# A change to a kernel

A Trainium2 kernel in raw Bass. Each change is traced through the code before it is run; then its result is given, and at the end why.

## The inputs

From the reference program:

~~~python
D_MODEL = 1024
BATCH = 1
SEQ = 2048
DEPTH = 2
RET_HEADS = 4
RET_QK_DIM = 64
RET_V_DIM = 128
RET_CHUNK = 128
MLA_HEADS = 4
MLA_Q_RANK = 384
MLA_KV_RANK = 256
MLA_NOPE_DIM = 128
MLA_ROPE_DIM = 64
MLA_V_DIM = 128
ATTN_BLOCK = 128
ROPE_DIM = 64
ROPE_BASE = 10000.0
CONV_WIDTH = D_MODEL
CONV_KERNEL = 31
EPS = 1e-6
RET_WIDTH = RET_HEADS * RET_V_DIM
MLA_WIDTH = MLA_HEADS * MLA_V_DIM
MIX_WIDTH = RET_WIDTH + MLA_WIDTH
EV_SPLITS = (RET_HEADS * RET_QK_DIM, RET_HEADS * RET_QK_DIM, RET_WIDTH, RET_WIDTH,
             MLA_Q_RANK, MLA_KV_RANK, MLA_ROPE_DIM, MLA_WIDTH)
EV_IN_WIDTH = 2 * RET_HEADS * RET_QK_DIM + 2 * RET_WIDTH + MLA_Q_RANK + MLA_KV_RANK + MLA_ROPE_DIM + MLA_WIDTH
OD_IN_WIDTH = 3 * CONV_WIDTH
N_EVEN = (DEPTH + 1) // 2
N_ODD = DEPTH // 2
kernel_name = 'hybrid_retention_mla_conformer_encoder'
~~~

The reference program's inputs, by name, type and shape:

~~~text
x: float32 [1, 2048, 1024]
c: float32 [1, 1024]
positions: int32 [1, 2048]
ada_w: float32 [2, 1024, 3072]
ada_b: float32 [2, 3072]
pre_g: float32 [2, 1024]
post_g: float32 [2, 1024]
ev_w_in: float32 [1, 1024, 2752]
ev_dec_f: float32 [1, 4]
ev_dec_b: float32 [1, 4]
ev_q_norm_g: float32 [1, 384]
ev_w_uq: float32 [1, 384, 768]
ev_kv_norm_g: float32 [1, 256]
ev_w_ukv: float32 [1, 256, 1024]
ev_w_out: float32 [1, 1024, 1024]
od_w_in: float32 [1, 1024, 3072]
od_b_in: float32 [1, 3072]
od_dw_w: float32 [1, 31, 1024]
od_dw_b: float32 [1, 1024]
od_ln_g: float32 [1, 1024]
od_ln_b: float32 [1, 1024]
od_w_out: float32 [1, 1024, 1024]
~~~

## The kernel

This version passes the check below. Parts that the changes do not touch are left out, as marked.

~~~python
import math
from contextlib import ExitStack
import concourse.bass as bass
from concourse import mybir
F32 = mybir.dt.float32
F32R = mybir.dt.float32r
I32 = mybir.dt.int32
ALU = mybir.AluOpType
ACT = mybir.ActivationFunctionType
AX = mybir.AxisListType
P = 128
D = 1024
S = 2048
NT = S // P
KD = D // P
# ... lines 16 to 19 left out
NOPE, ROPE = 128, 64
# ... lines 21 to 23 left out
RET_COLS = 2 * H * DK + 2 * H * DV
MLA_COLS = QR + KVR + ROPE + H * DV
SCALE = float(NOPE + ROPE) ** -0.5
BANK = 512
C_ID, C_ONE, C_FWD, C_BWD, C_IDX, C_FREQ = 0, P, 2 * P, 3 * P, 4 * P, 4 * P + 4
C_END = C_FREQ + HALF
K_C, K_ADAB, K_PRE, K_LNG, K_LNB = 0, KD, 7 * KD, 9 * KD, 10 * KD
K_ODD, O_DWB, O_BIN, O_END = 11 * KD, TAPS, TAPS + 1, TAPS + 4
K_QG = K_ODD + KD * O_END
K_KVG = K_QG + QR // P
# ... lines 34 to 42 left out
def lined_up(at):
    return at + (RESIDUE - at) % LINE
class Room:
    def __init__(self, nc, *spans):
        self.nc = nc
        self.spans = [list(x) for x in spans]
    def take(self, name, shape, dt=F32):
        size = 4 * math.prod(shape[1:])
        for span in self.spans:
            at = lined_up(span[0]) if size >= LINE else (span[0] + 31) // 32 * 32
            if at + size <= span[1]:
                span[0] = at + size
                return self.nc.alloc_sbuf_tensor_at(name, shape, dt, offset=at)
        raise ValueError(f"no room for {name}: {self.spans}")
# ... lines 57 to 60 left out
def counters(nc, ctx):
    taken = []
    def end():
        nc.clear_and_free_semaphores(taken)
        nc.all_engine_barrier()
    def sem(name):
        taken.append(nc.alloc_semaphore(name=name))
        return taken[-1]
    ctx.callback(end)
    return sem
def open_store(nc, ctx, early):
    st = Store()
    def sb(name, shape, dt=F32):
        return ctx.enter_context(nc.sbuf_tensor(name, shape, dt))
    def sb_early(name, shape, dt=F32):
        return early.enter_context(nc.sbuf_tensor(name, shape, dt))
    st.const = sb("const", [P, C_FWD])
    st.cols = sb("cols", [P, K_END])
    st.silu_c = sb("silu_c", [P, KD])
    st.gain = sb("gain", [P, 2, KD])
    st.shift = sb("shift", [P, 2, KD])
    st.gate = [sb("gate0", [P, D])]
    st.q_w = sb("q_w", [P, H, 2])
    st.k_w = sb("k_w", [P, H, 2])
    st.c_w = sb("c_w", [P, 2, H])
    st.held = ctx.enter_context(nc.semaphore("held"))
    st.neg_half = sb("neg_half", [P, 8])
    st.tail = sb("tail", [P, 8])
    st.lg = sb("lg", [P, 2 * H])
    st.early_at = nc.sbuf_base
    st.cos = sb_early("cos", [P, NT, HALF])
    st.sin = sb_early("sin", [P, NT, HALF])
    st.table = sb_early("table", [P, C_END - C_FWD])
    st.decay = sb_early("decay", [P, H, P])
# ... lines 95 to 97 left out
    st.h_t = dram("h_t", [NT, P, D])
    st.ret_pack = dram("ret_pack", [NT, P, RP_END])
    st.mix = dram("mix", [S, D])
    st.q_t = dram("q_t", [H, P, S])
    st.k_t = dram("k_t", [H, P, S])
    st.qr_t = dram("qr_t", [H, ROPE, S])
    st.v = dram("v", [S, H * DV])
    st.mla_gate = dram("mla_gate", [S, H * DV])
    st.x1 = dram("x1", [S, D])
    st.conv = dram("conv", [KD, P, S])
    st.odd_gate = dram("odd_gate", [KD, P, S])
    return st
def setup(nc, st, const, cols, row, positions, turning, ada_w, layer, w, w_hi, w_lo, w_raw, w_in, xt, x_pieces, xn, ps_h, spare):
    with ExitStack() as ctx:
# ... lines 112 to 118 stand in the diff
        ang, turns_i, turns, red, bit = turning
        low = sb("low", [P, 2 * H])
# ... lines 121 to 127 left out
        ada = sb("ada", [P, NW, 2 * D])
# ... lines 129 to 131 left out
        sq = xn[:]
        ssq, ms, rstd = [[sb(f"{n}_x{i}", [P, 1]) for i in range(2)] for n in ("ssq", "ms", "rstd")]
# ... lines 134 to 137 left out
        x_ahead = [sem(f"x_ahead{i}") for i in range(2)]
        ada_in = [sem(f"ada_in{i}") for i in range(NW)]
# ... lines 140 to 153 left out
        sq_done = sem("sq_done")
        ms_done = sem("ms_done")
        rstd_done = sem("rstd_done")
        xn_done = sem("xn_done0")
        x0_turned = sem("x0_turned")
        w0_in = [sem(f"w0_in{k}") for k in range(KD // 2)]
# ... lines 160 to 164 left out
        def place(k):
            return k if k < NW else k - NW + NPE
        @block.sync
        def _(sp):
# ... lines 169 to 173 left out
            sp.dma_start(xt[:, 0, :], x_pieces[0]).then_inc(x_ahead[0], 16)
            def load_w(j, k, arrived):
# ... lines 176 to 187 stand in the diff
        @block.scalar
        def _(act):
# ... lines 190 to 192 left out
            act.activation(tiny[:, 1, :], tiny[:, 0, :], ACT.Exp, scale=-1.0).then_inc(a_step, 1)
            act.wait_ge(x_ahead[0], 16)
            act.activation(sq, xt[:, 0, :], ACT.Square, accum_out=ssq[0][:]).then_inc(sq_done, 1)
            act.wait_ge(rstd_done, 1)
            act.activation(xn[:], xt[:, 0, :], ACT.Copy, scale=rstd[0][:]).then_inc(xn_done, 1)
            act.wait_ge(e_ready, 1)
# ... lines 199 to 216 stand in the diff
            def norm(i):
                pool.wait_ge(sq_done, i + 1)
                pool.tensor_scalar(ms[i][:], ssq[i][:], 1.0 / D, EPS, ALU.mult, ALU.add).then_inc(ms_done, 1)
                pool.wait_ge(ms_done, i + 2)
                pool.tensor_tensor(rstd[i][:], ms[i][:], st.neg_half[:, 0:1], ALU.pow).then_inc(rstd_done, 1)
            norm(0)
# ... lines 223 to 233 left out
            for i, c in enumerate((-0.0019350051879882812, -3.0199159819e-07)):
                pool.wait_ge(red_step, 2 + i)
# ... lines 236 to 241 stand in the diff
            pool.wait_ge(bit_ready, 4)
# ... lines 243 to 249 stand in the diff
            pe.matmul(dec_ps[:, 0:2 * H], ones[0:1, :], dec_row[:],
                      start=True, stop=True).then_inc(dec_done, 1)
            pe.wait_ge(xn_done, 1)
            for k in range(KD):
                mm = pe.transpose(ps_h[k // 4][:, (k % 4) * P:(k % 4 + 1) * P], xn[:, k * P:(k + 1) * P], ident)
            mm.then_inc(x0_turned, 1)
            pe.wait_ge(c_ready, 1)
            for k in range(NPE):
                pe.wait_ge(ada_in[k], 16)
                for m in range(2 * KD):
                    mm = pe.matmul(mod_ps[:, m * NPE + k:m * NPE + k + 1], ada[:, k, m * P:(m + 1) * P], st.silu_c[:, k:k + 1],
                                   start=True, stop=True)
            mm.then_inc(mod_first, 1)
            pe.wait_ge(mod_sum, KD - NPE)
# ... lines 264 to 268 left out
        def _(dve):
# ... lines 270 to 313 left out
            for k in range(NPE, KD):
                dve.wait_ge(ada_in[place(k)], 16 if k < NW else 32)
                if k == NPE:
                    ins = dve.tensor_scalar(acc_ps[:], ada[:, k, :], st.silu_c[:, k:k + 1], None, ALU.mult)
                else:
                    dve.wait_ge(mod_sum, k - NPE)
                    ins = dve.scalar_tensor_tensor(acc if k == KD - 1 else acc_ps[:], ada[:, place(k), :],
# ... lines 321 to 330 stand in the diff
                dve.wait_ge(mod_turned, m + 1)
                ins = dve.tensor_reduce(mods[:, 4 * m:4 * m + 4], acc_ps[:, m * BANK:(m + 1) * BANK].rearrange("p (a b) -> p a b", b=P),
# ... lines 333 to 335 left out
            b0 = K_ADAB + layer * 3 * KD
            dve.tensor_tensor(st.shift[:, layer, :], mods[:, 0:KD], st.cols[:, b0:b0 + KD], ALU.add)
# ... lines 338 to 343 stand in the diff
            return ctx.enter_context(nc.sbuf_tensor(name, shape, dt))
        sem = counters(nc, ctx)
        ssq = sb("ssq", [P, 2])
        ms = sb("ms", [P, 2])
        rstd = sb("rstd", [P, 2])
# ... lines 349 to 356 left out
        def bank(name):
            return ctx.enter_context(nc.psum_tensor(name, [P, BANK], F32))
# ... lines 359 to 439 left out
            def norm(t, s, pair):
                if not (isinstance(t, int) and t < 2):
                    act.wait_ge(x_in[s], 16 * pair)
                act.activation(xn[:], xt[:, s, :], ACT.Square, accum_out=ssq[:, s:s + 1]).then_inc(ss_ready, 1)
                act.wait_ge(rstd_ready, t + 1)
                act.wait_ge(h_turned, t)
                act.activation(xn[:], xt[:, s, :], ACT.Copy, scale=rstd[:, s:s + 1]).then_inc(xn_ready, 1)
# ... lines 447 to 682 left out
def project_mla(nc, st, w_in, w_uq, w_ukv, first_raw, h_hi, h_lo, pack, in_raw, kr_keep, early, k_in, q_in, begun):
    with ExitStack() as ctx:
        def sb(name, shape, dt=F32):
            return ctx.enter_context(nc.sbuf_tensor(name, shape, dt))
        sem = counters(nc, ctx)
# ... lines 688 to 706 left out
        ssq = sb("ssq2", [P, 2])
        ms = sb("ms2", [P, 2])
        rstd = sb("rstd2", [P, 2])
        cn = sb("cn", [P, QR + KVR])
        kr = sb("kr", [P, 2, HALF])
        ct_hi, ct_lo, kn, qn, turned = in_raw
# ... lines 713 to 717 left out
        def bank(name):
            return ctx.enter_context(nc.psum_tensor(name, [P, BANK], F32))
# ... lines 720 to 771 left out
        turned_stored, rows_stored = begun.turned_stored, begun.rows_stored
        ident = st.const[:, C_ID:C_ID + P]
        tail_view = w_in.rearrange("(k a p) n -> k p a n", p=P, a=2)
        uq_view = w_uq.rearrange("(k p) n -> p k n", p=P)
        ukv_view = w_ukv.rearrange("(k p) n -> p k n", p=P)
        row_tiles = {n: a.rearrange("(n p) d -> n p d", p=P) for n, a in
                     (("mix", st.mix), ("v", st.v), ("mg", st.mla_gate))}
# ... lines 779 to 784 stand in the diff
                tile(t, t % 2, t // 2)
            with eng.Fori(1, NT // 2 - 1) as j:
# ... lines 787 to 790 left out
        def _(sp):
# ... lines 792 to 798 left out
            def store_turned(t, s):
                hold(sp, st, tq_out, t + 1)
                hold(sp, st, tk_out, 2 * t + 2)
                for view, b, n in ((k_view, 4, 4), (q_view, 0, 4), (qr_view, 8, 2)):
                    src = turned[s][:, b * P:(b + n) * P]
                    sp.dma_start(view[t], src.rearrange("p (b t) -> p b t", b=n)).then_inc(turned_stored[s], 16)
            def first_group():
                sp.wait_ge(mix_ready, NT - 1)
                sp.wait_ge(fwd_done, NT - 1)
                for s in range(2):
                    sp.wait_ge(turned_stored[s], 48 * 6)
                (q, qr, *ks) = early
# ... lines 811 to 815 left out
            def tile(t, s, pair):
# ... lines 817 to 821 left out
                if not (isinstance(t, int) and t == 0):
                    store_turned(t - 1, 1 - s)
                for name, src, ready in (("mg", mg, mg_out), ("mix", mixr, mix_ready), ("v", v_sb, v_out)):
                    hold(sp, st, ready, t + 1)
                    dst = row_tiles[name][t]
                    sp.dma_start(dst[:, 0:H * DV], src[:]).then_inc(rows_stored, 16)
            for k in range(KD // 2):
                sp.dma_start(wi_raw[:, 2 * k:2 * k + 2, LORA:], tail_view[k][:, :, RET_COLS + LORA:RET_COLS + MLA_COLS])\
                  .then_inc(tail_in[k], 16)
# ... lines 831 to 837 stand in the diff
            def split_h(t, s):
                act.wait_ge(ht_in, 16 * (t - 1))
                act.wait_ge(mg_done, t)
                act.activation(h_hi[s][:], ht[:], ACT.Copy).then_inc(hi_ready, 1)
            def turns_out(t, s, pair):
                act.wait_ge(tk_done, t + 1)
                act.wait_ge(turned_stored[s], 48 * pair)
                act.activation(turned[s][:, 4 * P:8 * P], ps_tk[:], ACT.Copy).then_inc(tk_out, 1)
                act.wait_ge(tr_done, t + 1)
                act.activation(turned[s][:, 8 * P:10 * P], ps_tr[:, 0:2 * P], ACT.Copy)
                act.activation(kr_keep[s * ROPE:(s + 1) * ROPE, bass.ds(pair * P, P)], ps_tr[0:ROPE, 2 * P:3 * P], ACT.Copy)\
                   .then_inc(tk_out, 1)
            def tile(t, s, pair):
                act.wait_ge(cq_done, t + 1)
                act.activation(cn[:, 0:QR], ps_cq[:, 0:QR], ACT.Square, accum_out=ssq[:, 0:1]).then_inc(ss_ready, 1)
                act.wait_ge(ckv_done, t + 1)
                act.wait_ge(ss_ready, 2 * t + 1)
                act.activation(cn[:, QR:], ps_ckv[:, 0:KVR], ACT.Square, accum_out=ssq[:, 1:2]).then_inc(ss_ready, 1)
# ... lines 856 to 858 left out
                act.activation(cn[:, 0:QR], ps_cq[:, 0:QR], ACT.Copy, scale=rstd[:, 0:1])
                act.activation(kr[:].rearrange("p a f -> p (a f)"), ps_ckv[:, KVR:KVR + ROPE], ACT.Copy)
                act.activation(cn[:, QR:], ps_ckv[:, 0:KVR], ACT.Copy, scale=rstd[:, 1:2]).then_inc(cn_ready, 1)
# ... lines 862 to 874 left out
                ends = isinstance(t, int) and t == NT - 1
# ... lines 876 to 888 left out
            def split_up():
                act.wait_ge(ukv_in, 16)
                for k in range(KVR // P):
                    act.activation(ukv_hi[:, k, :], ukv_raw[:, k, :], ACT.Copy,
                                   scale=st.cols[:, K_KVG + k:K_KVG + k + 1]).then_inc(up_hi, 1)
                act.wait_ge(uq_in, 16)
                for k in range(QR // P):
                    act.activation(uq_hi[:, k, :], uq_raw[:, k, :], ACT.Copy,
                                   scale=st.cols[:, K_QG + k:K_QG + k + 1]).then_inc(up_hi, 1)
# ... lines 898 to 907 left out
        def _(pool):
            def tile(t, s, pair):
                hold(pool, st, ss_ready, 2 * t + 2)
                pool.tensor_scalar(ms[:, 0:1], ssq[:, 0:1], 1.0 / QR, EPS, ALU.mult, ALU.add)
                pool.tensor_scalar(ms[:, 1:2], ssq[:, 1:2], 1.0 / KVR, EPS, ALU.mult, ALU.add).then_inc(ms_ready, 1)
                hold(pool, st, ms_ready, t + 1)
                pool.tensor_tensor(rstd[:], ms[:], st.neg_half[:, 0:2], ALU.pow).then_inc(rstd_ready, 1)
# ... lines 915 to 918 left out
                ends = isinstance(t, int) and t == NT - 1
                if ends:
                    pool.wait_ge(mg_done, NT)
# ... lines 922 to 934 stand in the diff
                pool.wait_ge(tail_hi, k + 1)
                pool.tensor_tensor(wi_lo[:, *at], wi_raw[:, *at], wi_hi[:, *at].bitcast(F32), ALU.subtract).then_inc(mg_lo, 1)
            over_tiles(pool, tile)
        @block.vector
        def _(dve):
            def split_h(t, s):
                hold(dve, st, hi_ready, t + 1)
                dve.tensor_tensor(h_lo[s][:], ht[:], h_hi[s][:].bitcast(F32), ALU.subtract).then_inc(lo_ready, 1)
            def tile(t, s, pair):
# ... lines 944 to 979 left out
                ends = isinstance(t, int) and t == NT - 1
# ... lines 981 to 1135 left out
        src = kr_keep[a * ROPE:(a + 1) * ROPE, 2 * q * P:2 * (q + 1) * P].rearrange("p (n t) -> p n t", t=P)
# ... lines 1137 to 1140 left out
        src = kr_keep[a * ROPE:(a + 1) * ROPE, 2 * q * P:2 * (q + 1) * P].rearrange("p (n t) -> p n t", t=P)
        dve.wait_ge(begun.kr_hi, 4 * q + 2 * a + 2)
        high = kr_rows(tensor, rows, q, a).bitcast(F32)
# ... lines 1144 to 1148 left out
def k_low(pool, begun, k_st, q):
    c = slice(q * BANK, (q + 1) * BANK)
    pool.wait_ge(begun.khi_done, q + 1)
    pool.tensor_tensor(begun.k_lo[:, c], k_st[:], begun.k_hi[:, c].bitcast(F32), ALU.subtract).then_inc(begun.klo_done, 1)
# ... lines 1153 to 1168 left out
        return nc.alloc_sbuf_tensor_at(name, [P, n], F32R, offset=offset)
    def sem(name):
        return ctx.enter_context(nc.semaphore(name))
# ... lines 1172 to 1176 left out
        sem(n) for n in ("khi_done", "klo_done", "kr_hi", "kr_ready", "rot_hi", "rot_ready", "qhi_done", "qlo_first")]
    f.turned_stored = [sem(f"turned_stored{i}") for i in range(2)]
    f.rows_stored = sem("rows_stored")
    return f
def attention(nc, st, ada_w, acc, kr_keep, early_at, early, k_in, q_in, begun, w_out, w_raw, w_lo, mix, mix_in, xt, x, x_in, out_stored):
    with ExitStack() as ctx:
        def sb(name, shape, dt=F32):
            return ctx.enter_context(nc.sbuf_tensor(name, shape, dt))
        sem = counters(nc, ctx)
# ... lines 1186 to 1200 left out
        w_hi = nc.alloc_sbuf_tensor_at("wo_hi", [P, KD, D], F32R, offset=w_hi_at)
# ... lines 1202 to 1221 left out
        def bank(name):
            return ctx.enter_context(nc.psum_tensor(name, [P, BANK], F32))
# ... lines 1224 to 1253 left out
        k_view = st.k_t.rearrange("h p (q t) -> h q p t", t=BANK)
        v_view = st.v.rearrange("(q b p) (h d) -> h q p b d", p=P, b=QB, d=DV)
        q_view = st.q_t.rearrange("h p (g t) -> h g p t", t=GQ)
        qr_view = st.qr_t.rearrange("h r (g t) -> h g r t", t=GQ)
# ... lines 1258 to 1291 left out
        def first(n):
# ... lines 1293 to 1298 left out
        def _(sp):
            def load_k(m4, q):
                sp.dma_start(k_st[q][:], k_view[m4 // QB][q]).then_inc(k_in[q], 16)
            def load_v(m4, q):
                sp.dma_start(v_st[q][:], v_view[m4 // QB][q]).then_inc(v_in[q], 16)
            def load_q(m):
                sp.dma_start(q_st[:], q_view[m // QB][m % QB]).then_inc(q_in, 16)
                sp.dma_start(qr_st[0:ROPE, :], qr_view[m // QB][m % QB]).then_inc(q_in, 16)
                sp.dma_start(qr_st[ROPE:P, :], qr_view[m // QB][m % QB]).then_inc(q_in, 16)
            def group(n, s, score, values, write):
                if isinstance(n, int) and n == NG:
                    sp.wait_ge(s_done, 16 * NG)
                    for (k, c), arrived in zip(pieces[:KD], wo_in[:KD]):
                        sp.dma_start(w_raw[:, k, c], w_out[k * P:(k + 1) * P, c]).then_inc(arrived, 16)
                for b in range(QB):
# ... lines 1314 to 1337 left out
                    if isinstance(n, int) and n == NG and b == 1:
                        for (k, c), arrived in zip(pieces[KD:], wo_in[KD:]):
                            sp.dma_start(w_raw[:, k, c], w_out[k * P:(k + 1) * P, c]).then_inc(arrived, 16)
                        sp.wait_ge(q_ready, NG)
                        sp.wait_ge(rot_ready, NG)
                        sp.wait_ge(klo_done, 4 * NG)
                        sp.wait_ge(out_stored, 16 * (NG - 3))
# ... lines 1345 to 1350 stand in the diff
            sp.wait_ge(begun.rows_stored, 48 * NT)
            for q in range(QB):
# ... lines 1353 to 1356 left out
        def _(act):
# ... lines 1358 to 1360 left out
            def exps(n, s, b, kb):
# ... lines 1362 to 1366 left out
                act.activation(probs[s][b][:, kb * BANK:(kb + 1) * BANK], bank_of(n, b, kb), ACT.Exp, bias=bias[b % 2][:],
                               scale=SCALE, accum_out=sums[s][:, b, kb:kb + 1]).then_inc(exp_done, 1)
# ... lines 1369 to 1373 left out
            def w_piece(n, b, i):
                for j in w_steps(n, b)[i:i + 1]:
# ... lines 1376 to 1381 left out
                    act.activation(w_hi[:, k, c], w_raw[:, k, c], ACT.Copy).then_inc(wohi_done, 1)
            def group(n, s, score, values, write):
                for b in range(QB):
                    turned = turned_in(n, b, values, write)
# ... lines 1386 to 1521 left out
        def _(pe):
# ... lines 1523 to 1562 left out
            def group(n, s, score, values, write):
                for b in range(QB):
                    turned = turned_in(n, b, values, write)
# ... lines 1566 to 1596 left out
        return w_hi, w_hi_at
def even_out(nc, st, x, acc, h_all, w_hi, w_lo, low, high, ps_a, ps_b, xn, xt1, wp, wp_src, mix, mix_in, xt0, x_in, out_stored):
    with ExitStack() as ctx:
        def sb(name, shape, dt=F32):
            return ctx.enter_context(nc.sbuf_tensor(name, shape, dt))
        sem = counters(nc, ctx)
        xt = [xt0, xt1]
        m_hi = [low.take(f"m_hi{i}", [P, D], F32R) for i in range(2)]
# ... lines 1605 to 1613 stand in the diff
        ps_y = [ps_a[:, 0:D], ps_b[:, 0:D]]
        ps_m = ps_a[:, D:2 * D]
        ps_x = ps_b[:, D:2 * D]
        wp_raw, wp_hi, wp_lo = wp
        row_in = sem("row_in")
# ... lines 1619 to 1627 left out
        mhi_done = sem("mhi_done")
        mlo_done = sem("mlo_done")
# ... lines 1630 to 1688 left out
        def _(act):
            def split_mix(t, s):
                act.wait_ge(m_turned, t + 1)
                if not (isinstance(t, int) and t < 2):
                    act.wait_ge(y_done, t - 1)
                act.activation(m_hi[s][:], ps_m[:], ACT.Copy).then_inc(mhi_done, 1)
            def next_norm(t, s):
                act.wait_ge(x1_done, t + 1)
                act.activation(sq, x1[s], ACT.Square, accum_out=ssx).then_inc(ssx_done, 1)
                act.wait_ge(rx_done, t + 1)
                act.wait_ge(x_turned, t)
                act.activation(xn[:], x1[s], ACT.Copy, scale=rx).then_inc(xn_done, 1)
            def turned_out(t):
                act.wait_ge(x_turned, t + 1)
                for k in range(KD):
                    ins = act.activation(h_all[:, k, bass.ds(t * P, P)], ps_x[:, k * P:(k + 1) * P], ACT.Identity,
                                         scale=st.gain[:, 1, k:k + 1], bias=st.shift[:, 1, k:k + 1])
                ins.then_inc(h_done, 1)
            def tile(t, s, pair, first, ahead):
# ... lines 1708 to 1713 left out
                if ahead:
                    act.wait_ge(y_done, t + 1)
                    act.activation(sq, ps_y[s][:], ACT.Square, accum_out=ssy).then_inc(ssy_done, 1)
# ... lines 1717 to 1726 left out
        def _(pool):
            def rstd(ss, ms, r, n, before, mid, done):
# ... lines 1729 to 1732 left out
            def tile(t, s, pair, first, ahead):
                if not first:
                    rstd(ssx, msx, rx, t, ssx_done, msx_done, rx_done)
# ... lines 1736 to 1739 left out
                rstd(ssy, msy, ry, t + 1, ssy_done, msy_done, ry_done)
                hold(pool, st, yn_done, t + 1)
                hold(pool, st, x_in[s], 16 * pair + 16)
                pool.tensor_tensor(x1[s], x1[s], xt[s][:], ALU.add).then_inc(x1_done, 1)
            over_tiles(pool, tile)
        @block.vector
        def _(dve):
            def split_mix(t, s):
# ... lines 1748 to 1757 stand in the diff
                    dve.tensor_tensor(st.gate[1][:], ps_x, st.gate[1][:], ALU.mult).then_inc(gate_ready, 1)
                hold(dve, st, ry_done, t + 1)
                hold(dve, st, x1_stored[s], 16 * pair)
                if not first:
# ... lines 1762 to 1768 left out
            split_mix(0, 0)
            reduce_mods(0)
# ... lines 1771 to 1776 stand in the diff
            reduce_mods(1)
            b0 = K_ADAB + 3 * KD
# ... lines 1779 to 1787 left out
        def _(pe):
# ... lines 1789 to 1802 left out
            def tile(t, s, pair, first, ahead):
# ... lines 1804 to 1824 left out
                if first:
# ... lines 1826 to 1838 left out
                mm.then_inc(gate_done, 1)
            turn_mix(0, 0, 0)
# ... lines 1841 to 1851 stand in the diff
        G_TAPS = 11
        V_TAPS = TAPS - G_TAPS
# ... lines 1854 to 1864 left out
        SLOTS = [(i, tb) for i in range(2) for tb in range(2)] + [(i, tb) for tb in range(2, TB) for i in range(2)]
        SLOTS += whole(B, 1) + whole(A, 1)
        for c, before in ((2, whole(G, 0)[0:3]), (3, whole(G, 0)[3:4]), (4, whole(G, 1)), (5, whole(G, 2)[0:3]),
                          (6, whole(G, 2)[3:4]), (7, whole(G, 3))):
# ... lines 1869 to 1872 left out
        NSLOT = len(SLOTS)
        HALF_READ = NSLOT - 6
# ... lines 1875 to 1881 stand in the diff
        for i in range(1, 3):
            at = lined_up(low.spans[0][0])
            wp_lo.append(low.take(f"wp_lo{i}", [P, KD, P], F32R))
            wp_raw.append(nc.alloc_sbuf_tensor_at(f"wp_raw{i}", [P, KD, P], F32, offset=at))
            wp_hi.append(low.take(f"wp_hi{i}", [P, KD, P], F32R))
        product = [low.take(f"product{h}", [P, HS]) for h in range(2)]
        u = [high.take("u0", [P, S + 2 * PAD])]
        conv_g = high.take("conv_g", [P, S])
        conv_o = [low.take("conv_o0", [P, HS])[:], high.take("conv_o1", [P, HS])[:]]
        u.append(high.take("u1", [P, S + 2 * PAD]))
        gate = [st.gate[0][:, i * BANK:(i + 1) * BANK] for i in range(2)]
        ps = [ps_a[:, n * BANK:(n + 1) * BANK] for n in range(NB)]
        acc = [ps_b[:, h * HS:(h + 1) * HS] for h in range(2)]
        ssy, msy, ry, ssx, msx, rx = tail["small"]
        y15, x15, xt15, xn15, ps_x15 = tail["y"], tail["x1"], tail["xt"], tail["xn"], tail["ps_x"]
# ... lines 1897 to 1908 left out
        added = sem("added")
        conv_done = sem("conv_done")
# ... lines 1911 to 1917 stand in the diff
        x_added = sem("x_added")
        x_squared = sem("x_squared")
# ... lines 1920 to 1924 left out
        w_view = w_in.rearrange("(k p) (a c m) -> a c p k m", p=P, a=3, m=P)
# ... lines 1926 to 1960 left out
        def _(sp):
            def load_w(i):
                m, c = PARTS[i]
                sp.dma_start(wp_raw[places[i]][:], w_view[SRC[m]][c]).then_inc(wp_in[places[i]], 16)
# ... lines 1965 to 2046 left out
        def _(act):
# ... lines 2048 to 2069 left out
            def gated(s, c, tb):
# ... lines 2071 to 2076 left out
                act.dma_start(st.odd_gate[c][:, tb * BANK:(tb + 1) * BANK], gate[n % 2]).then_inc(gate_stored[n % 2], 16)
            def next_w(ks):
                for k in ks:
                    act.wait_ge(next_in[k], 16)
                    act.activation(w_hi[:, k, :], w_raw[:, k, :], ACT.Copy).then_inc(o.whi_done, 1)
            def high(tb, ks):
                c = slice(tb * BANK, (tb + 1) * BANK)
                for k in ks:
                    act.activation(h_hi[:, k, c], h_all[:, k, c], ACT.Copy).then_inc(hhi_done, 1)
            def turned_out(t):
                for k in range(KD):
                    ins = act.activation(h_all[:, k, t * P:(t + 1) * P], ps_x15[:, k * P:(k + 1) * P], ACT.Identity,
                                         scale=st.gain[:, 1, k:k + 1], bias=st.shift[:, 1, k:k + 1])
                ins.then_inc(h_ready, 1)
            high(0, range(0, 3))
            act.activation(product[0][:], y15, ACT.Square, accum_out=ssy).then_inc(y_squared, 1)
# ... lines 2093 to 2097 left out
            act.activation(product[1][:], x15, ACT.Square, accum_out=ssx).then_inc(x_squared, 1)
            sigmoid(0, 0, 0)
            act.wait_ge(x_rstd, 2)
            act.activation(xn15[:], x15, ACT.Copy, scale=rx).then_inc(x_normed, 1)
# ... lines 2102 to 2106 left out
            high(3, range(KD))
            split_w(2)
            act.wait_ge(pads_done, 4)
            for s, (i, tb) in enumerate(SLOTS):
# ... lines 2111 to 2119 left out
                if s == NSLOT - 5:
                    next_w(range(0, 3))
                if s == NSLOT - 4:
# ... lines 2123 to 2125 left out
                if s == TURN_N - 1:
                    act.wait_ge(o.n_turned, 1)
                    for k in range(KD):
# ... lines 2129 to 2136 stand in the diff
                s = slot_of(PARTS.index((A, c)), tb)
                dve.wait_ge(z_done, s + 1)
# ... lines 2139 to 2180 left out
            def norm(t):
                dve.wait_ge(o.rv_done, t + 1)
                if t == 0:
                    dve.wait_ge(conv_stored[0], 16 * KD)
                dve.wait_ge(o.n_turned, t)
                dve.tensor_scalar(o.nt[:], o.ps_v, o.mv[:, 0:1], o.rv[:, 1:2], ALU.subtract, ALU.mult).then_inc(o.n_done, 1)
# ... lines 2187 to 2263 left out
def odd_tiles(nc, ctx, st, room, soon, ps_b, out):
    o = Store()
    def at(name, offset, shape=(P, KD, P), dt=F32):
        return nc.alloc_sbuf_tensor_at(name, list(shape), dt, offset=offset)
    def sem(name):
        return ctx.enter_context(nc.semaphore(name))
# ... lines 2270 to 2274 left out
    o.m_hi = [at("mo_hi0", soon.u1, dt=F32R), room.take("mo_hi1", [P, KD, P], F32R)]
    o.m_lo = [at("mo_lo0", soon.u1 + 4 * D, dt=F32R), room.take("mo_lo1", [P, KD, P], F32R)]
    o.xt = [at("x_o0", soon.conv_o1, (P, D)), room.take("x_o1", [P, D])]
    o.yn = room.take("yn_o", [P, D])
    o.res = [room.take(f"res{i}", [P, D]) for i in range(2)]
    small = Room(nc, (soon.small, soon.small + 512))
    o.stats = small.take("stats_o", [P, 2, 6])
    o.mv = small.take("mv_o", [P, 2])
    o.rv = small.take("rv_o", [P, 2])
    o.ssy, o.msy, o.ry = [small.take(f"{n}_o", [P, 1]) for n in ("ssy", "msy", "ry")]
    o.ps_v, o.ps_n = ps_b[:, 0:D], ps_b[:, D:2 * D]
    o.whi_done = sem("wzhi_done")
    o.wlo_done = sem("wzlo_done")
# ... lines 2288 to 2293 stand in the diff
    o.var_done = sem("var_done")
    o.rv_done = sem("rv_done")
# ... lines 2296 to 2299 left out
    o.mhi_done = sem("mohi_done")
    o.mlo_done = sem("molo_done")
# ... lines 2302 to 2306 left out
def odd_out(nc, st, w_hi, w_lo, o, ps_a):
    with ExitStack() as ctx:
        sem = counters(nc, ctx)
        vt, gt, xt, nt, act_t, m_t, m_hi, m_lo, yn, res = o.vt, o.gt, o.xt, o.nt, o.act_t, o.m_t, o.m_hi, o.m_lo, o.yn, o.res
# ... lines 2311 to 2313 left out
        n_done, n_turned, act_done, m_done, mhi_done, mlo_done = o.n_done, o.n_turned, o.act_done, o.m_done, o.mhi_done, o.mlo_done
# ... lines 2315 to 2335 left out
        def _(sp):
# ... lines 2337 to 2344 left out
            def load_x(t, s):
                sp.dma_start(xt[s][:], x1_tiles[t]).then_inc(x_in[s], 16)
            def tile(t, s, pair, ahead):
                if ahead >= 4:
                    load_v(t + 4, s)
                if ahead >= 2:
                    load_g(t + 2, s)
                hold(sp, st, res_done, t + 1)
                sp.dma_start(out_tiles[t], res[s][:]).then_inc(res_stored[s], 16)
# ... lines 2354 to 2359 stand in the diff
        @block.scalar
        def _(act):
            def activate(t):
# ... lines 2363 to 2366 left out
                for k in range(KD):
                    ins = act.activation(act_t[:, k, :], ps_n[:, k * P:(k + 1) * P], ACT.Silu,
                                         scale=st.cols[:, K_LNG + k:K_LNG + k + 1], bias=st.cols[:, K_LNB + k:K_LNB + k + 1])
# ... lines 2370 to 2375 left out
            def tile(t, s, pair, ahead):
                if ahead >= 1:
# ... lines 2378 to 2381 left out
                act.activation(act_t[:].rearrange("p k t -> p (k t)"), ps_y[s], ACT.Square, accum_out=ssy[:]).then_inc(ssy_done, 1)
            over_tiles(act, tile)
        @block.gpsimd
        def _(pool):
# ... lines 2386 to 2395 left out
            def tile(t, s, pair, ahead):
# ... lines 2397 to 2407 left out
                pool.tensor_tensor(res[s][:], yn[:], xt[s][:], ALU.add).then_inc(res_done, 1)
            over_tiles(pool, tile)
        @block.vector
        def _(dve):
            def norm(t):
                hold(dve, st, v_turned, t + 1)
                for n in range(2):
                    ins = dve.bn_stats(stats[:, n, :], ps_v[:, n * BANK:(n + 1) * BANK])
                ins.then_inc(stats_done, 1)
                hold(dve, st, stats_done, t + 1)
                dve.bn_aggr(mv[:], stats[:].rearrange("p a b -> p (a b)")).then_inc(mv_done, 1)
                hold(dve, st, rv_done, t + 1)
                hold(dve, st, n_turned, t)
                dve.tensor_scalar(nt[:], ps_v, mv[:, 0:1], rv[:, 1:2], ALU.subtract, ALU.mult).then_inc(n_done, 1)
# ... lines 2422 to 2500 left out
def hybrid_trunk(nc, consts, columns, rows, positions, x, ada_w, ev_w_in, ev_w_uq, ev_w_ukv, ev_w_out,
                 od_w_in, od_w_out, out):
    with ExitStack() as ctx:
        early = ExitStack()
        st = open_store(nc, ctx, early)
        st.rows = rows
        shared, weights, raws = ExitStack(), ExitStack(), ExitStack()
        shared.enter_context(nc.sbuf_tensor("to_line", [P, (lined_up(nc.sbuf_base) - nc.sbuf_base) // 4], F32))
        spare = nc.alloc_sbuf_tensor_at("mod_sums", [P, 2 * D], F32, offset=nc.sbuf_base)
        h_hi = [shared.enter_context(nc.sbuf_tensor(f"h_hi{i}", [P, KD, P], F32R)) for i in range(2)]
        h_lo = [shared.enter_context(nc.sbuf_tensor(f"h_lo{i}", [P, KD, P], F32R)) for i in range(2)]
# ... lines 2512 to 2515 left out
        w_hi = weights.enter_context(nc.sbuf_tensor("w1_hi", [P, KD, RET_COLS], F32R))
        w1_at = (nc.sbuf_base + 31) // 32 * 32
        w_lo = weights.enter_context(nc.sbuf_tensor("w1_lo", [P, KD, RET_COLS], F32R))
        w_raw = nc.alloc_sbuf_tensor_at("w1_raw", [P, KD, RET_COLS], F32, offset=w1_at)
        xt = weights.enter_context(nc.sbuf_tensor("xt", [P, 2, D], F32))
        xn = weights.enter_context(nc.sbuf_tensor("xn", [P, D], F32))
        ps_h = [weights.enter_context(nc.psum_tensor(f"ps_h{i}", [P, BANK], F32)) for i in range(2)]
        x_pieces = [x[(NT - 1 - i) * P:(NT - i) * P, :] for i in range(2)]
        w_in = [weights.enter_context(nc.semaphore(f"w1_in{j}")) for j in range(3)]
# ... lines 2525 to 2532 left out
        kr_keep = raws.enter_context(nc.sbuf_tensor("kr_keep", [P, S // 2], F32, side="right"))
        first_raw = raws.enter_context(nc.sbuf_tensor("first_raw", [P, KD, lora], F32, side="right"))
# ... lines 2535 to 2538 left out
        ahead = [(first_raw[:, k:k + 4, :], first_view[:, k:k + 4, RET_COLS:RET_COLS + lora]) for k in (0, 4)]
# ... lines 2540 to 2546 left out
        k_in = [ctx.enter_context(nc.semaphore(f"k_in{i}")) for i in range(4)]
        q_in = ctx.enter_context(nc.semaphore("q_in"))
        begun = first_scores(nc, ctx, lined_up(st.early_at), early_at)
# ... lines 2550 to 2553 left out
        KB = 1024
        ctx.enter_context(nc.sbuf_tensor("to_line2", [P, (lined_up(nc.sbuf_base) - nc.sbuf_base) // 4], F32))
        base = nc.sbuf_base
        with ExitStack() as modulation:
            acc = modulation.enter_context(nc.sbuf_tensor("mod_acc", [P, 3 * D], F32, side="right"))
            acc_at, end = nc.sbuf_top, nc.sbuf_top + 12 * KB
            w_raw, w_lo = [nc.alloc_sbuf_tensor_at(n, [P, KD, D], dt, offset=base) for n, dt in (("wo_raw", F32), ("wo_lo", F32R))]
            low = Room(nc, (base + 32 * KB, base + 48 * KB))
            mix = [low.take(f"mix_e{i}", [P, D]) for i in range(2)]
            xt0 = low.take("x_e0", [P, D])
            mix_in = [ctx.enter_context(nc.semaphore(f"mix_in{i}")) for i in range(2)]
            x_in = [ctx.enter_context(nc.semaphore(f"xe_in{i}")) for i in range(2)]
            out_stored = ctx.enter_context(nc.semaphore("out_stored"))
            w_hi, w_hi_at = attention(nc, st, ada_w[1], acc, kr_keep, early_at, first_in, k_in, q_in, begun, ev_w_out, w_raw, w_lo,
# ... lines 2568 to 2570 left out
        h_all = nc.alloc_sbuf_tensor_at("h_all", [P, KD, S], F32, offset=h_at)
        st.gate.append(nc.alloc_sbuf_tensor_at("gate1", [P, D], F32, offset=after_h))
        wp = [nc.alloc_sbuf_tensor_at(n, [P, KD, P], dt, offset=after_h + at * KB)
              for n, dt, at in (("wp_raw0", F32, 8), ("wp_hi0", F32R, 4), ("wp_lo0", F32R, 8))]
        wp_src = od_w_in.rearrange("(k p) (a c m) -> a c p k m", p=P, a=3, m=P)[1][0]
        xn = nc.alloc_sbuf_tensor_at("xn_e", [P, D], F32, offset=acc_at - 4 * KB)
        xt1 = nc.alloc_sbuf_tensor_at("x_e1", [P, D], F32, offset=acc_at + 8 * KB)
        ps_a, ps_b = [ctx.enter_context(nc.psum_tensor(n, [P, 4 * BANK], F32)) for n in ("ps_a", "ps_b")]
        low = Room(nc, (low.spans[0][0], w_hi_at))
        high = Room(nc, (after_h + 12 * KB, acc_at - 4 * KB))
        tail = even_out(nc, st, x, acc, h_all, w_hi, w_lo, low, high, ps_a, ps_b, xn, xt1, wp, wp_src, mix, mix_in, xt0, x_in, out_stored)
        h_lo = nc.alloc_sbuf_tensor_at("h_left", [P, KD, S], F32R, offset=h_at)
        h_hi = nc.alloc_sbuf_tensor_at("ho_hi", [P, KD, S], F32R, offset=base)
        w_place = [P, KD, 2, D]
        w_raw = nc.alloc_sbuf_tensor_at("w_last", w_place, F32, offset=h_at)[:, :, 0, :]
        w_lo = nc.alloc_sbuf_tensor_at("w_last_lo", w_place, F32R, offset=h_at)[:, :, 0, :]
        w_hi = nc.alloc_sbuf_tensor_at("w_last_hi", w_place, F32R, offset=base)[:, :, 0, :]
        low = Room(nc, (base + 64 * KB, h_at))
        high = Room(nc, (after_h + 12 * KB, end))
        soon = Store()
        soon.product = lined_up(base + 80 * KB)
        soon.conv_o0 = soon.product + 8 * KB
        soon.small = soon.conv_o0 + 4 * KB
        soon.u0 = lined_up(after_h + 12 * KB)
        soon.conv_g = lined_up(soon.u0 + 4 * (S + 2 * PAD))
        soon.conv_o1 = soon.conv_g + 8 * KB
# ... lines 2597 to 2603 stand in the diff
def kernel(**inputs):
    import numpy as np
# ... lines 2606 to 2615 left out
~~~

## The check

Each version is built for the chip and then run in the instruction-level simulator with its race detector on. The run must end, and the outputs must be finite and agree with the reference within bounds. A version can fail by a data race, a semaphore race, a deadlock, NaN or inf, wrong values, a read of memory that it has not written, or a refusal by the build. The simulator fills memory that was never written with NaN and refuses most reads of bytes that still belong to an earlier tile.

## Change 1, to the kernel above

~~~diff
--- before.py
+++ after.py
@@ -112,7 +112,7 @@
         def sb(name, shape, dt=F32):
             return ctx.enter_context(nc.sbuf_tensor(name, shape, dt))
         sem = counters(nc, ctx)
-        NW, NPE = 5, 2
+        NW, NPE = 6, 2
         dec_row = sb("dec_row", [1, 2 * H])
         pos_i = sb("pos_i", [P, NT], I32)
         pos = sb("pos", [P, NT])
@@ -176,12 +176,13 @@
                 sp.dma_start(w_raw[:, 2 * k:2 * k + 2, j * BANK:(j + 1) * BANK],
                              w_view[k][:, :, j * BANK:(j + 1) * BANK]).then_inc(arrived, 16)
             for k in range(KD):
+                if k == NW:
+                    sp.dma_start(xt[:, 1, :], x_pieces[1]).then_inc(x_ahead[1], 16)
                 if k >= NW:
-                    load_w(0, k - NW, w0_in[k - NW])
                     sp.wait_ge(mod_sum, k - NW + 1)
                 sp.dma_start(ada[:, place(k), :], ada_view[k][:, 0:2 * D]).then_inc(ada_in[place(k)], 16)
-            load_w(0, 3, w0_in[3])
-            sp.dma_start(xt[:, 1, :], x_pieces[1]).then_inc(x_ahead[1], 16)
+            for k in range(KD // 2):
+                load_w(0, k, w0_in[k])
             for j in range(1, 3):
                 for k in range(KD // 2):
                     load_w(j, k, w_in[j])
@@ -199,18 +200,18 @@
             act.activation(st.q_w[:], expq[:], ACT.Exp)
             act.activation(st.k_w[:], expk[:], ACT.Exp)
             act.activation(st.c_w[:].rearrange("p d h -> p (d h)"), expw[:], ACT.Exp).then_inc(a_step, 1)
+            act.wait_ge(x_ahead[1], 16)
+            act.wait_ge(x0_turned, 1)
+            act.activation(sq, xt[:, 1, :], ACT.Square, accum_out=ssq[1][:]).then_inc(sq_done, 1)
+            act.wait_ge(rstd_done, 2)
+            act.activation(xn[:], xt[:, 1, :], ACT.Copy, scale=rstd[1][:])
             for k in range(KD // 2):
                 at = slice(2 * k, 2 * k + 2), slice(0, BANK)
                 act.wait_ge(w0_in[k], 16)
                 act.activation(w_hi[:, *at], w_raw[:, *at], ACT.Copy).then_inc(whi_done, 1)
-            act.wait_ge(x_ahead[1], 16)
-            act.wait_ge(x0_turned, 1)
-            act.activation(sq, xt[:, 1, :], ACT.Square, accum_out=ssq[1][:]).then_inc(sq_done, 1)
             act.wait_ge(red_step, 5)
             act.activation(st.sin[:].rearrange("p t f -> p (t f)"), red[:, 0, :], ACT.Sin)
             act.activation(st.cos[:].rearrange("p t f -> p (t f)"), red[:, 1, :], ACT.Sin)
-            act.wait_ge(rstd_done, 2)
-            act.activation(xn[:], xt[:, 1, :], ACT.Copy, scale=rstd[1][:])
         @block.gpsimd
         def _(pool):
             pool.memset(st.neg_half[:], -0.5).then_inc(ms_done, 1)
@@ -236,6 +237,8 @@
                 pool.tensor_scalar(bit[:], turns[:], c, None, ALU.mult).then_inc(bit_ready, 1)
                 pool.wait_ge(bit_ready, 2 + i)
                 pool.tensor_tensor(red[:], red[:], bit[:], ALU.add).then_inc(red_step, 1)
+                if i == 0:
+                    norm(1)
             pool.wait_ge(red_step, 4)
             pool.tensor_scalar(red[:, 0, :], red[:, 0, :], 3.1415925, -3.1415925, ALU.min, ALU.max)
             pool.tensor_scalar(red[:, 1, :], red[:, 1, :], 1.5707963267948966, 3.1415925, ALU.add, ALU.min).then_inc(bit_ready, 1)
@@ -243,7 +246,6 @@
             pool.tensor_scalar(red[:, 1, :], red[:, 1, :], -3.1415925, None, ALU.max).then_inc(red_step, 1)
             pool.wait_ge(whi_done, 1)
             pool.tensor_tensor(w_lo[:, 0:2, 0:BANK], w_raw[:, 0:2, 0:BANK], w_hi[:, 0:2, 0:BANK].bitcast(F32), ALU.subtract)
-            norm(1)
         @block.tensor
         def _(pe):
             pe.wait_ge(small_in, 80)
@@ -321,10 +323,12 @@
                                                    st.silu_c[:, k:k + 1], acc_ps[:], ALU.mult, ALU.add)
                 ins.then_inc(mod_sum, 1)
             folds()
-            for k in range(1, KD // 2):
+            def first_lo(k):
                 at = slice(2 * k, 2 * k + 2), slice(0, BANK)
                 dve.wait_ge(whi_done, k + 1)
                 dve.tensor_tensor(w_lo[:, *at], w_raw[:, *at], w_hi[:, *at].bitcast(F32), ALU.subtract)
+            first_lo(1)
+            first_lo(2)
             dve.wait_ge(mod_first, 1)
             step(dve.tensor_reduce(mods_pe[:], mod_ps[:, 0:2 * KD * NPE].rearrange("p (m k) -> p m k", k=NPE), AX.X, ALU.add))
             for m in range(4):
@@ -338,6 +342,7 @@
             step(dve.tensor_tensor(scale1[:], mods[:, KD:2 * KD], st.cols[:, b0 + KD:b0 + 2 * KD], ALU.add))
             dve.scalar_tensor_tensor(st.gain[:, layer, :], scale1[:], 1.0,
                                      st.cols[:, K_PRE + layer * KD:K_PRE + (layer + 1) * KD], ALU.add, ALU.mult)
+            first_lo(3)
 def project_retention(nc, st, x, xt, xn, ps_h, w_hi, w_lo, w_raw, w_in, h_hi, h_lo, pack, ahead, ada_w):
     with ExitStack() as ctx:
         def sb(name, shape, dt=F32):
@@ -779,6 +784,7 @@
         q_view = st.q_t.rearrange("h p (n t) -> n p h t", t=P)
         k_view = st.k_t.rearrange("h p (n t) -> n p h t", t=P)
         qr_view = st.qr_t.rearrange("(b h) r (n t) -> n (h r) b t", h=2, t=P)
+        begun.last_turned, begun.last_rows = turned[1], ((k_view, 4, 4), (q_view, 0, 4), (qr_view, 8, 2))
         block = ctx.enter_context(nc.Block())
         def over_tiles(eng, tile):
             for t in range(3):
@@ -831,7 +837,6 @@
             sp.dma_start(ukv_raw[:], ukv_view).then_inc(ukv_in, 16)
             sp.dma_start(uq_raw[:], uq_view).then_inc(uq_in, 16)
             over_tiles(sp, tile)
-            store_turned(NT - 1, 1)
             sp.wait_ge(turned_stored[0], 48 * NT // 2)
         @block.scalar
         def _(act):
@@ -922,13 +927,12 @@
                     k_low(pool, begun, early[2], 0)
                 hold(pool, st, ro_ready, t + 1)
                 pool.tensor_tensor(mixr[:], mixr[:], pack[s][:, RP_G:RP_G + BANK], ALU.mult).then_inc(mix_ready, 1)
-                if ends:
-                    k_low(pool, begun, early[3], 1)
                 hold(pool, st, rot_mul, 2 * t + 2)
                 hold(pool, st, tr_done, t)
                 pool.tensor_tensor(rot[:, :, 0], rc[:, :, 0], rs[:, :, 1], ALU.subtract)
                 pool.tensor_tensor(rot[:, :, 1], rc[:, :, 1], rs[:, :, 0], ALU.add).then_inc(rot_done, 1)
                 if ends:
+                    k_low(pool, begun, early[3], 1)
                     k_low(pool, begun, early[4], 2)
             for k in range(KD // 4):
                 at = slice(2 * k, 2 * k + 2), slice(MG, MLA_COLS)
@@ -1345,6 +1349,9 @@
                         for i in range(2):
                             sp.dma_start(mix[i][:], st.mix[i * P:(i + 1) * P, :]).then_inc(mix_in[i], 16)
                         sp.dma_start(xt[:], x[0:P, :]).then_inc(x_in, 16)
+            for view, b, n in begun.last_rows:
+                src = begun.last_turned[:, b * P:(b + n) * P]
+                sp.dma_start(view[NT - 1], src.rearrange("p (b t) -> p b t", b=n)).then_inc(begun.turned_stored[1], 16)
             for i in range(2):
                 sp.wait_ge(begun.turned_stored[i], 48 * NT // 2)
             load_k(0, QB - 1)
@@ -1605,9 +1612,8 @@
         m_lo0 = low.take("m_lo0", [P, D], F32R)
         ssy, msy, ry, ssx, msx, rx = small = [st.tail[:, i:i + 1] for i in range(6)]
         sq = high.take("sq_e", [P, D])[:]
-        post_at = lined_up(high.spans[0][0])
-        post = nc.alloc_sbuf_tensor_at("post", [P, D], F32, offset=post_at)
         m_lo = [m_lo0, high.take("m_lo1", [P, D], F32R)]
+        post = high.take("post", [P, D])
         scale1 = high.take("scale_e", [P, KD])
         mods = high.take("mods_e", [P, 2 * KD])
         x1 = [acc[:, i * D:(i + 1) * D] for i in range(2)]
@@ -1748,10 +1754,10 @@
                 hold(dve, st, mhi_done, t + 1)
                 dve.tensor_tensor(m_lo[s][:], ps_m[:], m_hi[s][:].bitcast(F32), ALU.subtract).then_inc(mlo_done, 1)
             def tile(t, s, pair, first, ahead):
-                if ahead:
+                if not ahead:
+                    return
+                if not first:
                     split_mix(t + 1, 1 - s)
-                else:
-                    return
                 if isinstance(t, int) and t == 1:
                     dve.wait_ge(gate_done, 2)
                     dve.wait_ge(row_in, 32)
@@ -1771,6 +1777,7 @@
             dve.wait_ge(bias_in, 32)
             dve.tensor_tensor(st.gate[0][0:1, :], st.gate[0][0:1, :], xn[0:1, :], ALU.add).then_inc(bias_done, 1)
             dve.tensor_tensor(acc[0:1, 2 * D:3 * D], acc[0:1, 2 * D:3 * D], sq[0:1, :], ALU.add).then_inc(bias_done, 1)
+            split_mix(1, 1)
             dve.wait_ge(gate_done, 1)
             dve.wait_ge(row_in, 32)
             dve.tensor_tensor(st.gate[0][:], ps_x, post[:], ALU.mult).then_inc(gate_ready, 1)
@@ -1841,11 +1848,11 @@
             turn_mods(0)
             over_tiles(pe, tile)
         return dict(y=ps_y[1], x1=x1[1], xt=xt1, xn=xn, ps_x=ps_x, small=small)
-def odd_in(nc, st, w_in, h_all, h_lo, h_hi, w_next, w_raw, w_hi, w_lo, tail, low, high, ps_a, ps_b, wp, o):
+def odd_in(nc, st, w_in, h_all, h_lo, h_hi, w_next, w_raw, w_hi, w_lo, tail, low, high, ps_a, ps_b, wp, o, later):
     with ExitStack() as ctx:
         def sb(name, shape, dt=F32):
             return ctx.enter_context(nc.sbuf_tensor(name, shape, dt))
-        sem = counters(nc, ctx)
+        sem = counters(nc, later)
         TB = S // BANK
         HS = S // 2
         NB = 4
@@ -1875,7 +1882,7 @@
         BEGINS = (6, 17, 28, 38, 49, 59, 70, 80)
         U_AT = (24, 24, 22, 26, 27, 23, 27)
         LAST = KD - 1
-        TURN_V, TURN_N, TURN_V1 = NSLOT - 8, NSLOT - 5, NSLOT - 3
+        TURN_V, TURN_N, TURN_V1 = NSLOT - 8, NSLOT - 5, NSLOT - 2
         STATS_AT, STATS_ADDS, NORM_AT = V_TAPS + 11, 7, V_TAPS + 15
         LATE = 3
         wp_raw, wp_hi, wp_lo = [[x] for x in wp]
@@ -1911,7 +1918,7 @@
         conv_stored = [sem(f"conv_stored{h}") for h in range(2)]
         next_in = [sem(f"next_in{k}") for k in range(KD)]
         gate_done = sem("gate_done_o")
-        gate_stored = [sem(f"gate_stored{i}") for i in range(2)]
+        gate_stored = o.gate_stored
         y_squared = sem("y_squared")
         y_rstd = sem("y_rstd")
         y_scaled = sem("y_scaled")
@@ -2129,8 +2136,6 @@
                         ins = act.activation(o.act_t[:, k, :], o.ps_v[:, k * P:(k + 1) * P], ACT.Silu,
                                              scale=st.cols[:, K_LNG + k:K_LNG + k + 1], bias=st.cols[:, K_LNB + k:K_LNB + k + 1])
                     ins.then_inc(o.act_done, 1)
-            for i in range(2):
-                act.wait_ge(gate_stored[i], 16 * 2 * KD)
         @block.vector
         def _(dve):
             def glu(c, tb):
@@ -2288,6 +2293,7 @@
     o.v_in = [sem(f"vt_in{i}") for i in range(2)]
     o.g_in = [sem(f"gt_in{i}") for i in range(2)]
     o.x_in = [sem(f"xo_in{i}") for i in range(2)]
+    o.gate_stored = [sem(f"gate_stored{i}") for i in range(2)]
     o.v_turned = sem("v_turned")
     o.stats_done = sem("stats_done_o")
     o.mv_done = sem("mv_done_o")
@@ -2354,6 +2360,8 @@
                 if ahead >= 2:
                     load_x(t + 2, s)
             load_x(1, 1)
+            for i in range(2):
+                sp.wait_ge(o.gate_stored[i], 16 * 2 * KD)
             over_tiles(sp, tile)
             for s in range(2):
                 sp.wait_ge(res_stored[s], 16 * NT // 2)
@@ -2597,7 +2605,7 @@
         soon.u1 = soon.conv_o1 + 4 * KB
         room = Room(nc, (base + 64 * KB, soon.product), (after_h + 4 * KB, soon.u0))
         o = odd_tiles(nc, ctx, st, room, soon, ps_b, out.rearrange("a s d -> (a s) d"))
-        odd_in(nc, st, od_w_in, h_all, h_lo, h_hi, od_w_out, w_raw, w_hi, w_lo, tail, low, high, ps_a, ps_b, wp, o)
+        odd_in(nc, st, od_w_in, h_all, h_lo, h_hi, od_w_out, w_raw, w_hi, w_lo, tail, low, high, ps_a, ps_b, wp, o, ctx)
         odd_out(nc, st, w_hi, w_lo, o, ps_a)
 ARRAYS = ("consts", "columns", "rows", "positions", "x", "ada_w", "ev_w_in", "ev_w_uq", "ev_w_ukv", "ev_w_out",
           "od_w_in", "od_w_out")
~~~

### Trace

1. Hunks in order.
- `setup`: `NW` 5 to 6; `ada`, `ada_in`, `place`, `mod_sum`.
- `setup` SP: `xt[:, 1, :]` load moves to `k == NW`; `load_w(0, k, w0_in[k])` moves after the `ada` loop.
- `setup` ACT: tile 1's `Square` and `Copy` move ahead of the `w_hi` copies; `sq`, `xn`, `ssq[1]`, `rstd[1]`.
- `setup` Pool: `norm(1)` moves into the `red` loop at `i == 0`.
- `setup` DVE: `first_lo(1)`, `first_lo(2)` stay, `first_lo(3)` goes last; `w_lo`, `whi_done`.
- `project_mla`: records `begun.last_turned`, `begun.last_rows`; drops `store_turned(NT - 1, 1)`; `k_low(..., 1)` moves after `rot_done`.
- `attention` SP: issues the three stores of tile 15 on `turned_stored[1]`.
- `even_out`: `post` gets its own bytes after `m_lo1`; DVE `split_mix(1, 1)` moves before the `gate_done` wait.
- `odd_in`: `counters(nc, later)`; `TURN_V1` becomes `NSLOT - 2`; `gate_stored` comes from `o`; ACT's closing wait is removed.
- `odd_tiles` allocates `gate_stored`; `odd_out` SP waits on it; `hybrid_trunk` passes `ctx`.

2. `ada` slots with `NW = 6`, `NPE = 2`. `place(k)` gives 0 to 5, then 2 for k = 6 and 3 for k = 7. SP waits `mod_sum >= 1` at k = 6 and `>= 2` at k = 7. DVE reads slot 2 at k = 2 and slot 3 at k = 3, each with `ins.then_inc(mod_sum, 1)`, so both reloads follow the reads. DVE waits for 32 on `ada_in[2]` and `ada_in[3]`, and the second DMA on each is issued only after DVE has waited for 16. PE reads slots 0 and 1, never reloaded. The slots are sound.

3. Space. `ada` grows by 2 × 1024 × 4 = 8192 bytes a partition. Several `setup` allocations are left out, so the total cannot be formed.

4. ACT on `xn`. The `Square` writes `sq = xn[:]` after `x0_turned >= 1`, which the last transpose raises; matmuls complete in order, so all eight reads of `xn` are done. The `Copy` waits `rstd_done >= 2`, raised by `norm(1)` behind `sq_done >= 2`, so the two writes are ordered. Can the move close a cycle? `norm(1)` sits behind `red_step >= 2` and Pool's `red` add. ACT waits on `red_step` only later, at 5. DVE needs `whi_done` at `first_lo(1)`, after its `mod_sum` loop. `xt[:, 1, :]` is issued before the first `mod_sum` wait on SP. The DVE lines before 314 and `folds()` are left out; the printed lines form no cycle. In `norm(1)`, `ms_done >= 3` counts the memset, `norm(0)` and its own first instruction.

5. `first_lo(3)` waits `whi_done >= 4`, the fourth ACT copy, behind `w0_in[3]`. It writes `w_lo[:, 6:8, 0:512]`, disjoint from rows 0:2 (Pool), 2:4 and 4:6. Readers come after the `all_engine_barrier()` in `end()`.

6. Moved stores of tile 15. The removed call carried `hold(sp, st, tq_out, 16)` and `hold(sp, st, tk_out, 32)`. The writers of `turned[1]` are compute instructions of `project_mla`, which ends in `nc.all_engine_barrier()`, so the reads in `attention` follow them. Count: slot 1 holds tiles 1 to 13, seven times 48 = 336, plus 48 here gives 384 = `48 * NT // 2`, the value SP waits for before `load_k(0, QB - 1)`. The semaphore belongs to `ctx` and survives the stage. `first_group` waits for 288 and is untouched.

7. Does `attention` overwrite `turned[1]` while the three DMAs read it? The old store of tile 15 also had no wait inside `project_mla`, which closed on `turned_stored[0]` only; the wait for slot 1 already stood in `attention`. The window therefore still ends at the same `sp.wait_ge`, and only its start moves later. A writer ordered behind that wait stays ordered. The second question is ownership: `turned` comes from `in_raw`, and the read now happens after `attention` has allocated. If an `attention` tensor took and wrote those bytes first, the read would be refused, but such a write would have raced the old store as well. The allocation lines are left out.

8. `k_low(..., 1)` waits `khi_done >= 2`. `rot_done` for tile 15 now comes earlier, which removes a dependency. `klo_done` still counts q = 0, 1, 2 in order. Most consumers of `klo_done` are left out; a cycle would need `rot_done` to depend on the second increment, and it depends on `rot_mul` and `tr_done` only.

9. `post`. It used to share the bytes of `m_lo1`, which forced `split_mix(1, 1)` after `tensor_tensor(st.gate[0][:], ps_x, post[:])`. With separate bytes that order is no longer needed; `high` grows by about 4 KiB, and the span's ends are not formable. The load of `post` counts on `row_in`, still waited at 32. The calls to `split_mix` run 0, 1, then t + 1 for t = 1 to 14, sixteen increments of `mlo_done` as before, provided `first` means t = 0.

10. Does the earlier `split_mix(1, 1)` deadlock? It holds for `mhi_done >= 2`, so ACT's `split_mix(1, 1)` needs `m_turned >= 2`, and `y_done` is skipped for t < 2. PE must turn mix tile 1 before anything that needs `gate_ready`. The gate matmul needs `bias_done`, which DVE raises on the two lines above the new call. The order of `turn_mix(1, ...)` and `gate_done` within PE's first tile is left out. The bank question closes: DVE reads `ps_m` after ACT's copy completes, and `ps_x` lies in `ps_b`.

11. `counters(nc, later)`. `end()` now runs when `ctx` closes, so neither the clear nor its barrier stands between `odd_in` and `odd_out`. Semaphores stay allocated, so `odd_out` gets fresh ones and no stale count is met; the total cannot be counted against the 256 on the core, of which some are reserved. Is cross-stage data still ordered? `w_hi`, `w_lo`, `vt`, `act_t` pass through semaphores held in `o`. `ps_a` holds the banks `ps` in `odd_in` and is passed to `odd_out`; `o.m_hi[0]` aliases `u1` and `o.xt[0]` aliases `conv_o1`. Here the reuse of `ps_a` relies on a barrier at the end of `nc.Block()`. The old code cleared semaphores before its barrier, which is only sound if all engines have already joined at the block's exit. That points to a join there, but the Trainium skill does not say, and no verdict rests on it.

12. `gate_stored`. Per slot, KD × TB / 2 = 16 stores of 16 give 256 = `16 * 2 * KD`. The wait moves from ACT to SP in `odd_out`, ahead of `over_tiles`, where `load_g(t + 2, s)` reads `st.odd_gate`. Completion is known only from the full count, as the Trainium skill's page "DMA: Bandwidth & Descriptors" states, and 256 is that count. `load_x(1, 1)` precedes the wait but reads `x1`. The stores read `st.gate[0]`, which no printed `odd_out` line writes. Loads of gate tiles 0 and 1 lie in lines left out. Other stores of `odd_in` only gain time, since the clear comes later.

13. `TURN_V1 = NSLOT - 2` stays inside `SLOTS` and is distinct from `TURN_V` and `TURN_N`. It delays one transpose by a slot; its waits are left out.

14. Weighing. No printed line yields a certain fault. Possible ones, in order of meeting: space for `ada` at build, the read of `turned[1]` from `attention`, a PE order cycle at `split_mix(1, 1)`, and buffer reuse without `end()` after `odd_in`. The riskiest new access that can be traced is the late store of `turned[1]`, closed by the barrier before it and by `sp.wait_ge(begun.turned_stored[i], 48 * NT // 2)` after it. A pass is forecast, with a race or stale read as the remaining risk.

Verdict before the run: it passes the check (chance of passing: 62 in 100).

### Result

The version passed the check. It also gave the right result on a Trainium2 chip.

## Why change 1 passed

A near version failed with a data race:

~~~text
RaceCondition: Single-core race (core 0)
WRITE(m_lo1_8703) without proper synchronization with prior op WRITE(post_8702) that updates row_in to 16, but this WRITE only waited on row_in >= 0 since its last clear or decrement (289 increments before that are not counted). The prior op is SDMA packets on HWDGE queue of SP (qSPDynamicHW) engines 0,1,2,3,4,5,6,7,8,9,10,11,12,13,14,15 (#462 on engine 0).
Prior Instruction I-8711 :  SP DMACopy out=[dt.float32@post_8702_set:[[1024, 128], [1, 1024]]] in=[dt.float32@in_rows_dram_set+2048:[[0, 128], [1, 1024]]] queue=qSPDynamicHW mode=Copy oob_is_err=True cce_op=AluOpType.bypass single_packet=False ant_dge_precooked=True  update:S[row_in]+=16
[cut]
~~~

From that version to this one:

~~~diff
--- before.py
+++ after.py
@@ -1613,7 +1613,6 @@
         ssy, msy, ry, ssx, msx, rx = small = [st.tail[:, i:i + 1] for i in range(6)]
         sq = high.take("sq_e", [P, D])[:]
-        post_at = lined_up(high.spans[0][0])
-        post = nc.alloc_sbuf_tensor_at("post", [P, D], F32, offset=post_at)
         m_lo = [m_lo0, high.take("m_lo1", [P, D], F32R)]
+        post = high.take("post", [P, D])
         scale1 = high.take("scale_e", [P, KD])
         mods = high.take("mods_e", [P, 2 * KD])
~~~

The weakest place is DVE's `split_mix(1, 1)` in `even_out`, which writes `m_lo[1]` (`m_lo1`). It now runs before `dve.wait_ge(row_in, 32)` and before `dve.tensor_tensor(st.gate[0][:], ps_x, post[:], ALU.mult)`.

Before the change, `post` was allocated at `post_at = lined_up(high.spans[0][0])`, the offset that `high.take("m_lo1", ...)` then took, so both names covered the same 4096 bytes a partition. That was protected because the write came from the first `tile` call, behind the `row_in` wait and behind `dve.wait_ge(gate_ready, 1)`, which waits for the read of `post`.

The line that keeps the new order right is `post = high.take("post", [P, D])`. `Room.take` advances the span, so `post` and `m_lo1` are disjoint and need no order.

The near version kept the alias. Its message names a write to `m_lo1` against the SP DMA into `post` (I-8711, `row_in += 16`), with no wait on `row_in`. The later instruction is cut from the message; it is likely the subtract in `split_mix(1, 1)`, whose printed wait is on `mhi_done`.

The rule comes from the message and agrees with the Trainium skill's page "DMA: Bandwidth & Descriptors": a DMA's bytes are known to have landed only once its semaphore has its full count. With a wait added but the alias kept, `post` would be overwritten before its read (not run).

The trace in hindsight. Step 9 decided it: it found that `post` shared bytes with `m_lo1` and that separate bytes free the earlier `split_mix(1, 1)`. Step 14 ranked the `turned[1]` store as riskiest, while the near run failed at `post`.

Step 8 is false in "depends on `rot_mul` and `tr_done` only": for tile 15 Pool also waits on `mg_done >= 16`, `khi_done >= 1` and `ro_ready >= 16` first.

Steps 3, 4, 7, 8, 9, 10, 11, 12 and 13 rested partly on left-out lines; step 11 guessed a join at block exit. The pass settles space, semaphore count, the PE order cycle, ownership of `turned[1]` and buffer reuse after `odd_in` for the check; the chip run gave the right result.

To carry over. When an instruction moves earlier past a wait, check whether its output was placed with `alloc_sbuf_tensor_at` on the same offset as another tensor. The wait it passed may be what kept it apart from that tensor's DMA load and its last read.
